# A change to a kernel

A Trainium2 kernel in raw Bass. Each change is traced through the code before it is run; then its result is given, and at the end why.

## The inputs

From the reference program:

~~~python
D_MODEL = 1024
BATCH = 1
SEQ = 256
DEPTH = 2
DEC_BATCH = 8
DEC_SEQ = 4
PAST_LEN = 1024
PAGE_SIZE = 128
HEAD_DIM = 64
ROT_DIM = HEAD_DIM // 4
ROPE_THETA = 500000.0
NORM_EPS = 1e-6
SCALE = HEAD_DIM ** -0.5
NEG_INF = -1e30
TINY = 1e-30
FORCE = 1e9
DIL_PATTERNS = ((128, 1), (512, 4), (2048, 16))
N_DIL = len(DIL_PATTERNS)
A_HEADS = 8
A_KV = 2
A_REP = A_HEADS // A_KV
A_WIDTH = A_HEADS * HEAD_DIM
A_QBLOCK = 128
B_WIDTH = D_MODEL // 2
CONV_W = 3
C_HEADS = 8
C_KV = 2
C_REP = C_HEADS // C_KV
C_WIDTH = C_HEADS * HEAD_DIM
CMP_LEN = 32
CMP_STRIDE = 16
CMP_HIDDEN = 2 * HEAD_DIM
SLC_BLOCK = 64
SLC_TOP = 16
WIN_C = 512
BAND = 128
C_QBLOCK = 64
N_NSA_ROWS = 4
N_BRANCH = 3
IN_NAMES = tuple(n for n, _ in IN_SPLITS)
IN_OFFSETS = tuple(int(v) for v in np.cumsum([w for _, w in IN_SPLITS])[:-1])
N_IN = sum(w for _, w in IN_SPLITS)
kernel_name = 'hybrid_dilated_conv_nsa_decoder_step'
~~~

The reference program's inputs, by name, type and shape:

~~~text
x_prompt: float32 [1, 256, 1024]
x_sample: float32 [8, 4, 1024]
cache_dil1_kv: float32 [2, 8, 128, 2, 2, 64]
cache_dil4_kv: float32 [2, 8, 512, 2, 2, 64]
cache_dil16_kv: float32 [2, 8, 1024, 2, 2, 64]
cache_win_kv: float32 [2, 8, 512, 2, 2, 64]
state_conv: float32 [2, 8, 2, 512]
cache_nsa_kv: float32 [2, 80, 128, 4, 2, 64]
page_table: int32 [8, 8]
norm_g: float32 [2, 1024]
w_in: float32 [2, 1024, 9752]
conv_w: float32 [2, 3, 512]
cmp_pe_k: float32 [2, 32, 64]
cmp_pe_v: float32 [2, 32, 64]
cmp_wk1: float32 [2, 2048, 128]
cmp_wk2: float32 [2, 128, 64]
cmp_wv1: float32 [2, 2048, 128]
cmp_wv2: float32 [2, 128, 64]
w_up_a: float32 [2, 512, 1024]
w_up_b: float32 [2, 512, 1024]
w_up_c: float32 [2, 512, 1024]
w_out: float32 [2, 1024, 1024]
final_norm_g: float32 [1024]
~~~

## The kernel

This version passes the check below. Parts that the changes do not touch are left out, as marked.

~~~python
import concourse.bass as bass
from concourse import mybir
import collections
import itertools
import numpy as np
FP32 = mybir.dt.float32
BF16 = mybir.dt.bfloat16
I32 = mybir.dt.int32
R32 = mybir.dt.float32r
ALU = mybir.AluOpType
ACT = mybir.ActivationFunctionType
AX = mybir.AxisListType
P = 128
D_MODEL = 1024
KT = D_MODEL // P
DEPTH = 2
SEQ = 256
REQ = 8
NEW = 4
NS = REQ * NEW
T = SEQ + NS
PROMPT_STORES = 3
POOL_PAGES = 15
POOL_PAGES_FIRST = 8
NEW_STORES = 3
PAST = 1024
PAGE = 128
PAGES = PAST // PAGE
HD = 64
HALF_ROT = 8
THETA = 500000.0
KV = 2
REP = 4
HEADS = KV * REP
EPS = 1e-6
NEG = -1e30
SCALE = HD ** -0.5
WIDTH = 512
WT = WIDTH // P
CMP_LEN, CMP_STRIDE, SLC = 32, 16, 64
NCP = (SEQ - CMP_LEN) // CMP_STRIDE + 1
NROW = (SEQ // 2 + 16) // 8
POS_ROW = SEQ // 2 // 8
NCS = (PAST - CMP_LEN) // CMP_STRIDE + 1
NBLK = PAST // SLC
NPH = (REQ * PAGES * 5) // 4
D1, D4, D16, WIN = 128, 512, 1024, 512
K16 = D16 // 16 * NEW
HB = 2
RB = REQ // HB
PARTS = (P, P, NS)
TOK0 = (0, P, 2 * P)
G_TOK = 7
KEYED = ("d1", "d4", "d16", "win", "slc")
NK = len(KEYED)
VW = NK * P
VCOL = {n: P * i for i, n in enumerate(KEYED)}
A_TYPES = ("d1", "d4", "d16")
FILLS_BANK = (("A", 0, REP - 1), ("A", 1, REP - 1), ("C", 1, REP - 1))
TILES = [("k", t) for t in KEYED] + [("cmp", 0), ("cmp", 1)] + [("q", t, r) for t in range(4) for r in range(REP)] + \
        [("v", t) for t in KEYED]
V_SLC = TILES.index(("v", "slc"))
V_FIRST, K_SLC = TILES.index(("v", "d1")), TILES.index(("k", "slc"))
RAW_AFTER = {("q", 2, 0): ("k", 0, 1), ("q", 3, 0): ("q", 0, 1), ("v", "d1"): ("q", 1, 1), ("v", "slc"): ("k", 1, 0)}
ROPE_AT = {4: ("k", 0, 0), 5: ("k", 1, 0), 7: ("k", 0, 1)} | {9 + 4 * t + 2 * h: ("q", t, h) for t in range(4) for h in range(2)}
NORM_AT = {10 + 2 * i: i for i in range(KT)}
MIX = P + K16 + 3 * NS
S_MIX, S_WIN = D4, D4 + MIX
S_WNEW = S_WIN + WIN
S_SNEW = S_WNEW + NS
S_SLC = S_SNEW + NS
S_CMP = S_SLC + PAST
S_ALL = S_CMP + 64
MASK_COLS = dict(a=3 * 256, c=256, cmp0=256, cmp1=256, sd4=D4, smix0=MIX, smix1=MIX, swin=WIN,
                 smisc0=P, smisc1=P)
def mask_at():
    at, out = 0, {}
    for name, n in MASK_COLS.items():
        out[name] = (at, at + n)
        at += n
    return out, at
class Now:
    layer = 0
def of_layer(key, layer):
    return (Now.layer if layer is None else layer, key)
class Signal:
    def __init__(self, nc, name, keys, by=1):
        self.sem, self.by, self.name = nc.alloc_semaphore(name), by, name
        self.place = {k: i + 1 for i, k in enumerate(keys)}
        assert len(self.place) == len(keys), name
        self.raised = 0
    def inc(self, key, layer=None):
        self.raised += 1
        assert self.place[of_layer(key, layer)] == self.raised, (self.name, key)
        return self.sem, self.by
    def at(self, key, layer=None):
        return self.sem, self.by * self.place[of_layer(key, layer)]
class Ring:
    def __init__(self, nc, name, keys, n, by=1, parts=lambda key: 1, free=True, first=0, given=(), restart=False,
                 slots=None):
        self.n, self.by, self.keys = n, by, list(keys)
        assert len(set(self.keys)) == len(self.keys), name
        self.full = [nc.alloc_semaphore(f"{name}{b}_full") for b in range(n)]
        self.free = [nc.alloc_semaphore(f"{name}{b}_free") for b in range(n)] if free else None
# ... lines 105 to 115 left out
    def buf(self, key, layer=None):
        return self.slot[of_layer(key, layer)]
    def fill(self, key, layer=None):
        return self.full[self.buf(key, layer)], self.by
    def is_full(self, key, layer=None):
        return self.full[self.buf(key, layer)], self.by * self.fills[of_layer(key, layer)]
    def release(self, key):
        k = of_layer(key, None)
        assert k not in self.released, k
        self.released.add(k)
        return self.free[self.slot[k]], 1
    def is_free(self, key):
        return self.free[self.buf(key)], self.nth[of_layer(key, None)] - 1
    def is_used(self, key, layer=None):
        return self.free[self.buf(key, layer)], self.nth[of_layer(key, layer)]
    def before(self, key):
        return self.last[of_layer(key, None)]
def wait(eng, sem_value):
    if sem_value[1] > 0:
        eng.wait_ge(*sem_value)
def prompt_units():
    return [(br, qt, r) for br in "AC" for qt in range(2) for r in range(REP)]
FEATS = [("za", kt) for kt in range(WT)] + [("zc", kt) for kt in range(WT)] + \
        [(kind, kt) for kt in range(WT) for kind in ("h", "c", "b", "zb")]
def unit_types(u):
    br, qt, _ = u
    if br == "C":
        return [("slc", "win")]
    return [A_TYPES] if qt == 0 else [A_TYPES[0:2], A_TYPES[2:3]]
def unit_chunks(u):
    return [(t, kb) for types in unit_types(u) for t in types for kb in range(u[1] + 1)]
def unit_turns(u):
    pieces = [(i, g) for i in range(len(unit_chunks(u))) for g in range(KV)]
    return [pieces[j:j + 4] for j in range(0, len(pieces), 4)]
def turns_in(u, part):
    n = len(unit_turns(u))
    return range(min(n, 2)) if part == 0 else range(2, n)
def steps(layer):
    out = []
    def splits(item, *quarters):
        return [(kind, item, q) for q in quarters for kind in ("round", "split")]
    def of_tile(kind, n):
        return (kind, ("tok", n // 4) if n < len(TILES) else ("feat", 0), n % 4)
    def tile_splits(*places):
        return [of_tile(kind, n) for n in places for kind in ("round", "split")]
    for i in range(len(TILES)):
        out.append(("proj", i))
        if i == 0:
            out += [of_tile("split", 2), of_tile("round", 3)]
            if layer == 0:
                out += [("square", 3), of_tile("split", 3)] + [("square", z) for z in range(4, KT)]
            else:
                out += [of_tile("split", 3), ("root",), ("rots",)]
        elif i < 4:
            out += tile_splits(*({1: (4,), 2: (5, 6), 3: (7,)}, {1: (4, 5), 2: (6,), 3: (7,)})[layer][i])
        else:
            out += tile_splits(i + 4)
        if (layer, i) == (0, 3):
            out += [("root",), ("rots",)]
        if i == (2 if layer else 5):
            out.append(("rnt",))
        for kind, z in (("nround", i - 1), ("nlow", i - 2), ("norm", i)):
            if z in NORM_AT:
                out.append((kind, NORM_AT[z]))
        if i in ROPE_AT:
            out.append(("rope",) + ROPE_AT[i])
        if i == TILES.index(("cmp", 1)):
            out.append(("pairs",))
    out += [("vturn", 1), ("vturn", 2), ("gc",), ("vturn", 3), ("vturn", 0)]
    units, feats, late = prompt_units(), list(FEATS), []
    def next_feat():
        n = len(FEATS) - len(feats)
        return [("feat",) + feats.pop(0)] + ([("pages", 0)] if n == 20 else [("pages", 1), ("pages", 2)] if n == 23 else [])
    coming = {kind: iter(range(4, len(FEATS))) for kind in ("round", "split")}
    def ahead(kind):
        return [(kind, ("feat", n // 4), n % 4) for n in itertools.islice(coming[kind], 1)]
    tail = lambda i: [("pturn", units[i], 1)] if i >= 0 and len(unit_turns(units[i])) > 2 else []
    pieces = [(hb, kind, bp, lh) for hb in range(HB) for kind in range(2) for bp in range(2) for lh in range(2)]
    begun = iter(pieces)
    begin = lambda: [(kind,) + z for z in itertools.islice(begun, 1) for kind in ("pround", "psplit")]
    w1_split = lambda kind, part: [("wround", kind, part), ("wsplit", kind, part)]
    blocks = {(0, 1): [("gates",)], (10, 0): [("ghid",)],
              (11, 0): [("ghidt",)], (12, 0): [("gkc",)], (13, 0): [("cscore", 0)], (14, 0): [("cturn", 0)],
              (10, 1): w1_split(0, 0), (11, 1): w1_split(0, 1),
              (14, 1): [("cpv", 0), ("gateC", 0)], (15, 0): [("cscore", 1)] + begin(), (15, 1): begin()}
    for i, u in enumerate(units):
        out.append(("score", u, 0))
        if i == 0:
            out.append(("gct",))
        second = (lambda kind: ahead(kind)) if i % 2 else (lambda kind: [])
        out += tail(i - 2) if u[0] == "C" else []
        out += ahead("round") + ahead("split")
        if len(unit_types(u)) == 2:
            out += next_feat() + tail(i - 2) + second("round") + [("score", u, 1)] + second("split") + late
        else:
            out += [("exp", u)] + next_feat() + (tail(i - 2) if u[0] == "A" else []) + second("round") + late + \
                [("scale", u)] + second("split")
        late = []
# ... lines 214 to 228 left out
    def piece():
        z = next(done)
        post = [("hpost",) + z[0:3]] if z[3] and z[0:3] != (1, 1, 1) else []
        return [("hid",) + z] + post + begin()
# ... lines 233 to 242 left out
           [("vc", 0), ("spv", 0, "win"), ("sturn", 1, "d4")] + piece() + \
           [("spv", 1, "d4"), ("sturn", 1, "mix"), ("imp", 0)] + piece() + \
           [("impsum", 0), ("spv", 1, "mix"), ("sturn", 1, "anew")] + piece() + \
           [("spv", 1, "anew"), ("soA", 1)] + piece() + [("kc", 1)] + piece() + \
           [("sgateA", 1), ("sscore", 1, "win")] + piece() + \
           [("sscore", 1, "cmp"), ("sexp", 1, "cmp"), ("sscore", 0, "slc0"), ("sscore", 0, "slc1"), ("sexp", 0, "slc")] + piece()
    out += [("cmpt", 1), ("sturn", 0, "cnew"), ("sscore", 1, "new"), ("hpost", 1, 1, 1), ("sturn", 0, "slc0"), ("imp", 1),
            ("spv", 0, "cnew"), ("vc", 1)] + splits(("gate", 0, 0), 0) + \
           [("sturn", 0, "slc1"), ("sexp", 1, "win"), ("impsum", 1)] + \
           [("sscore", 1, "slc0"), ("sscore", 1, "slc1"), ("sturn", 1, "win"), ("sexp", 1, "slc")] + splits(("gate", 0, 0), 1) + \
           [("gate", 0, 0, 0), ("spv", 1, "win"), ("spv", 0, "slc0")] + splits(("gate", 0, 0), 2) + \
           [("gate", 0, 0, 1), ("spv", 0, "slc1"), ("sturn", 1, "cnew"), ("soC", 0)] + splits(("gate", 0, 0), 3) + \
           [("sturn", 1, "slc0"), ("spv", 1, "cnew"), ("gate", 0, 0, 2), ("sturn", 1, "slc1"), ("sgateC", 0),
            ("osplit", 0), ("spv", 1, "slc0")] + splits(("up", 0, 0), 0, 1) + \
           [("gate", 0, 0, 3), ("spv", 1, "slc1")] + splits(("up", 0, 0), 2, 3) + splits(("gate", 0, 1), 0) + \
# ... lines 258 to 276 left out
def start(layer, i):
    return [(layer, ("start", i))] + [(layer, ("square", i))] * (layer > 0)
def program_steps():
    halves = lambda layer, q: [(layer, (kind, ("tok", 0), q)) for kind in ("round", "split")]
    starts = [start(0, i) for i in range(KT)]
    out = sum(starts[0:4], []) + halves(0, 0) + sum(starts[4:], []) + [(0, ("square", 0))] + halves(0, 1)
    out += [(0, ("square", 1)), (0, ("square", 2)), (0, ("round", ("tok", 0), 2))]
    for layer in range(DEPTH):
        out += steps(layer)
        for i in range(KT):
            out += [(layer, ("down", i // 4, i % 4))] + start(layer + 1, i)[::-1 if layer + 1 == DEPTH else 1]
            if 2 <= i < 6:
                out += [(layer, (kind, ("down", 1), i - 2)) for kind in ("round", "split")]
            elif i == 6 and layer + 1 < DEPTH:
                out += halves(layer + 1, 0) + halves(layer + 1, 1)
            elif i == 7 and layer + 1 < DEPTH:
                out.append((layer + 1, ("round", ("tok", 0), 2)))
    return out + [(DEPTH, ("root",)), (DEPTH, ("spread",))] + [(DEPTH, ("y", i)) for i in range(KT // 2)]
def trunk_program(nc, a, o):
    ALL = program_steps()
    STEPS = [s for layer, s in ALL if layer == 0]
    LAYERS = range(DEPTH)
    UNITS = prompt_units()
    MASK, NMASK = mask_at()
    SBUF_BASE = -(-nc.sbuf_base // 32) * 32
    of = lambda *kinds: [s for s in STEPS if s[0] in kinds]
    all_of = lambda *kinds: [(layer, s) for layer, s in ALL if s[0] in kinds]
    layered = lambda keys: [(layer, k) for layer in LAYERS for k in keys]
    place, row_end = {}, [0]
    def sb(name, shape, dt=FP32):
        place[name] = row_end[0]
        n = int(np.prod(shape[1:])) * (2 if dt == BF16 else 4)
        row_end[0] += -(-n // 32) * 32
        return nc.alloc_sbuf_tensor_at(name, shape, dt, offset=SBUF_BASE + place[name])
    def rounded(name, shape, tail="_r"):
        return nc.alloc_sbuf_tensor_at(name + tail, shape, R32, offset=SBUF_BASE + place[name])
# ... lines 313 to 364 left out
    ROWS = NROW - 1
# ... lines 366 to 370 left out
    PT = sb("PT", [P, 2, 768])
# ... lines 372 to 412 left out
    def col(at, n=1):
        return small[:, at:at + n]
# ... lines 415 to 426 left out
    least, which, hitv, dropv = col(173), col(174), col(176, 16), col(192, 16)
    slcx = col(208, 3)
    sgt = sb("sgt", [P, HB, 3, HEADS])
    ps = [nc.alloc_psum_tensor(f"bank{i}", [P, 512], FP32) for i in range(8)]
    pj_keys = []
    tr_keys, sc_keys, o_keys, pt_keys = [], [], [], []
    for layer, s in ALL:
# ... lines 434 to 454 left out
    PJ = Ring(nc, "proj_bank", pj_keys, 2)
    TR = Ring(nc, "turn_bank", tr_keys, 2)
    SC = Ring(nc, "score_bank", sc_keys, 2)
    O = Ring(nc, "out_bank", o_keys, 2)
    PTR = Ring(nc, "probT", pt_keys, 3, free=False)
# ... lines 460 to 466 left out
    big_keys = [("tok", g) for g in range(G_TOK)] + [("feat", i) for i in range(6)]
    for hb in range(HB):
        big_keys += [("kA", hb), ("win", hb), ("vA", hb)]
    BIG = Ring(nc, "big", layered(big_keys), 3, by=16, free=False, first=2, given=[(0, ("tok", 0))], restart=True)
    gate_keys = [("gate", fh, i) for fh in range(2) for i in range(3)] + [("down", nh) for nh in range(2)]
    up_keys = [("up", fh, i) for fh in range(2) for i in range(3)]
    GW = Ring(nc, "gate_weights", layered(gate_keys), 2, by=16, free=False, restart=True)
    UW = Ring(nc, "up_weights", layered(up_keys), 2, by=16, free=False, restart=True)
    loads = big_keys[0:-3] + [("kA", 1), ("vA", 1), ("win", 1), gate_keys[0]] + up_keys[0:2] + gate_keys[1:2]
    for gk, uk in zip(gate_keys[2:], up_keys[2:]):
        loads += [gk, uk]
    loads += gate_keys[-2:]
    assert sorted(loads) == sorted(big_keys + gate_keys + up_keys)
    def ring_of(k):
        return GW if k in gate_keys else UW if k in up_keys else BIG
    plain = big
    def bigb(k, big=big):
        if k in up_keys:
            return big[2][:, 2048 * UW.buf(k):2048 * (UW.buf(k) + 1)]
        if k == gate_keys[0]:
            return (paged if big is plain else paged_r)[1][:, :]
        return big[ring_of(k).buf(k)][:, :]
    def low(k):
        return bigb(k, big_r)
    def halves_of(k):
        return {(2, UW.buf(k, 0))} if k in up_keys else set() if k == gate_keys[0] else {(ring_of(k).buf(k, 0), h) for h in range(2)}
    def place_used_by(layer, k):
        sooner = [(z, j) for z in range(layer + 1) for j in (loads if z < layer else loads[0:loads.index(k)])]
        latest = {half: [z for z in sooner if half in halves_of(z[1])][-1:] for half in halves_of(k)}
        return sorted({z[0] for z in latest.values() if z}, key=sooner.index)
    split_keys = [k for k in big_keys if k[0] in ("tok", "feat")]
    def high_buf(k):
        return (gate_keys if k in gate_keys else split_keys).index(k) % 2
    def high(k):
        if k in up_keys:
            return kvp_r[:, 1 - UW.buf(k), :]
        return paged_r[high_buf(k)][:, :]
    FIRST_GATE = [qTC_high[:, :], kvp_r[:, 1, 0:1024], kvp_r[:, 0, 0:1024], kvp_r[:, 0, 1024:2048]]
    def high_part(k, q):
        return FIRST_GATE[q] if k == gate_keys[0] else split_part(high(k), k, q)
    def split_part(z, k, q):
        n = z.shape[1] // 4
        return z[:, n * q:n * (q + 1)]
    def high_used_by(layer, k):
        for keys in (gate_keys, up_keys, split_keys):
            if k in keys and keys.index(k) >= 2:
                return layer, keys[keys.index(k) - 2]
        if k in split_keys and layer:
            return layer - 1, gate_keys[-2 + high_buf(k)]
        return None
# ... lines 517 to 519 left out
    PAGE_PLACES = [paged[0], paged[1], big[0], long]
    PAGE_SLOTS = {("cmp", 0, 0): 1, ("cmp", 1, 0): 0, ("cmp", 0, 1): 1, ("cmp", 1, 1): 0, ("slc", 0, 1): 2,
                  ("slc", 0, 0): 1, ("slc", 1, 0): 0, ("slc", 1, 1): 3}
    HALF = RB * PAGES // 2
    def page_share(key, z):
        n = POOL_PAGES_FIRST if key[0:3] == ("cmp", 0, 0) else POOL_PAGES
        return [i for i in range(HALF * key[3], HALF * (key[3] + 1)) if (i % 2 == 0 and i < 2 * n) == (z == 0)]
    PG = [Ring(nc, f"pages_{who}", layered(page_keys), 8, by=16, parts=lambda key, z=z: len(page_share(key, z)),
               free=False, slots=lambda key: 2 * PAGE_SLOTS[key[0:3]] + key[3])
          for z, who in enumerate(("pool", "sp"))]
    def page_parts(piece):
        hb, kind, bp, lh = piece
        low = piece_rows(paged_r[PAGE_SLOTS[("cmp", kind, hb)]], piece)
        high = page_high[PIECES.index(piece) % 2].rearrange("p (m n) -> p m n", m=16)
        return [z.rearrange("p m (l n) -> p m l n", l=4) for z in (high, low)]
    def piece_rows(z, piece):
        _, _, bp, lh = piece
        rows = z[:, 2048 * bp:2048 * (bp + 1)].rearrange("p (m n) -> p m n", m=16)
        return rows[:, :, 64 * lh:64 * (lh + 1)]
    def piece_high(piece):
        return page_high[PIECES.index(piece) % 2].rearrange("p (m n) -> p m n", m=16)
    def pgb(key):
        return PAGE_PLACES[PAGE_SLOTS[key[0:3]]][:, :].rearrange("p (b g n) -> p b g n", b=RB, g=PAGES)
# ... lines 543 to 556 left out
    ROPED = [s[1:] for s in of("rope")]
# ... lines 558 to 567 left out
    HIDDEN = [s[0:4] for s in of("ghidt", "hid") if s[0] == "ghidt" or s[4] == 1]
    PIECES = [s[1:] for s in of("hid")]
    half_done = sig("half_of_hidden_done", [z for z in PIECES if z[3] == 0])
    pages_rounded, pages_split = sig("pages_rounded", PIECES), sig("pages_split", PIECES)
    w1_rounded, w1_split = (sig(n, [s[1:] for s in of("wround")]) for n in ("w1_rounded", "w1_split"))
# ... lines 573 to 585 left out
    dchain = nc.alloc_semaphore("dve_link")
    stored, stored_new = nc.alloc_semaphore("prompt_stored"), nc.alloc_semaphore("new_stored")
    copied = nc.alloc_semaphore("caches_copied")
    x_in = [nc.alloc_semaphore(f"x{i}_in") for i in range(KT // 2)]
    first_in = [nc.alloc_semaphore(f"first_weights{q}_in") for q in range(4)]
    g_in, const_in, late_in = [nc.alloc_semaphore(n) for n in ("norm_g_in", "constants_in", "late_constants_in")]
    x_kept = nc.dram_tensor("x_kept", [P, KT, T], FP32).ap()
    x_stored, x_back = nc.alloc_semaphore("x_stored"), nc.alloc_semaphore("x_back")
    set_up, y_ready, y_out = [nc.alloc_semaphore(n) for n in ("set_up", "y_ready", "y_out")]
    tanhs = [s for s in STEPS if s[0] == "gate" or (s[0] == "feat" and s[1][0] == "z")]
    tanh_slot = {s: i % 4 for i, s in enumerate(tanhs)}
    def tanh_free(s):
        i = tanhs.index(s)
        if i < 4:
            return None
        before = tanhs[i - 4]
        return PJ.is_used(before if before[0] == "feat" else ("up",) + before[1:])
    def pt_full(key):
        return TR.is_used(key + (len(unit_turns(key[1])) - 1,) if key[0] == "pturn" else key)
    def unit_used(u):
        return O.is_full(("o",) + u[0:2]) if u in FILLS_BANK else pv_done.at(("pv", u))
    def pt_used(layer, key):
        if key[2] == "slc1":
            return O.is_full(("o", "s", key[1]), layer)
        return pv_done.at(("spv",) + key[1:], layer)
    def pt_free(key):
        before = PTR.before(key)
        return pt_used(*before) if before else (None, 0)
    def big_used(layer, key):
        kind = key[0]
# ... lines 616 to 626 left out
    def pages_used(layer, key):
        kind, which, hb, h = key
        if kind == "cmp":
            return PJ.is_full(("hid", hb, which, h), layer)
        return O.is_full(("o", "s", hb), layer) if which else SC.is_full(("sscore", hb, "slc1"), layer)
    SROWS = {"d4": (("A",), [(P * c, P) for c in range(4)]),
# ... lines 633 to 638 left out
    SOFT = {"A": (0, 0, S_WIN, "mix"), "cmp": (1, S_CMP, 64, "cmp"), "win": (2, S_WIN, WIN + NS, "new"),
            "slc": (3, S_SNEW, NS + PAST, "slc1")}
    def conv_window(y):
        return y[:, SEQ + 2:SEQ + 2 + 6 * REQ].rearrange("p (b t) -> p b t", t=6)
    CONSTS = [(rot_c[:, :], a["rot_c"]), (rot_s[:, :], a["rot_s"]), (ident[:, :], a["ident"])]
    LATE = [(page_no[:, :], a["page_table"]), (identb[:, :], a["identb"]), (masks[:, :], a["masks"]),
# ... lines 645 to 647 left out
    def page_numbers(queue, z):
        queue.wait_ge(late_in, 16 * len(LATE))
        return [{i: queue.value_load(page_no[0:1, hb * RB * PAGES + i:hb * RB * PAGES + i + 1], min_val=0,
                                     max_val=NPH - 1) for h in range(2) for i in page_share(("cmp", 1 - z, hb, h), z)}
                for hb in range(HB)]
    def load_pages(queue, key, z, numbers):
        kind, which, hb, h = key
        if kind == "cmp" and hb == 0:
            queue.wait_ge(*big_used(Now.layer, split_keys[which - 2]))
        elif key[0:3] == ("slc", 0, 1):
            queue.wait_ge(*big_used(Now.layer, ("kA", 1)))
        elif key[0:3] == ("slc", 1, 1):
            queue.wait_ge(*PJ.is_full(("hid", 1, h, 1)))
        else:
            queue.wait_ge(*pages_used(*PG[z].before(key)))
        for i in page_share(key, z):
            b, g = divmod(i, PAGES)
            src = a["pool"][Now.layer, bass.ds(numbers[hb][i], 1), :, which + 2 * (kind == "slc"), :]
            queue.dma_start(pgb(key)[:, b, g, :], src.rearrange("a p n -> (a p) n")).then_inc(*PG[z].fill(key))
    with nc.Block() as block:
        @block.sync
        def _(sp):
            Now.layer = 0
            def load_x(i):
                sp.dma_start(x[:, 2 * i:2 * i + 2, :], a["x"][:, 2 * i:2 * i + 2, :]).then_inc(x_in[i], 16)
            def load_first(q):
                sp.dma_start(split_part(bigb(("tok", 0)), ("tok", 0), q), split_part(a["w_tok"][0, 0], ("tok", 0), q))\
                    .then_inc(first_in[q], 16)
            load_x(0)
            load_x(1)
            load_first(0)
            sp.wait_ge(x_in[0], 16)
            load_x(2)
            load_x(3)
            for q in range(1, 4):
                load_first(q)
            for dst, src in CONSTS:
                sp.dma_start(dst, src).then_inc(const_in, 16)
            for layer in LAYERS:
                Now.layer = layer
                n_copies = 0
                copies = [(n, b) for n in ("dil1", "dil4", "dil16", "win") for b in range(REQ)]
                def copy_cache(name, b):
                    old, new = a["cache_" + name], o["kept_" + name]
                    n = old.shape[2]
                    src = old[layer, b, NEW:n, :].rearrange("n c -> (n c)").rearrange("(s e) -> s e", s=16)
                    dst = new[layer, b, 0:n - NEW, :].rearrange("n c -> (n c)").rearrange("(s e) -> s e", s=16)
                    sp.dma_start(dst, src).then_inc(copied, 16)
                for key in loads:
                    if (layer, key) == (0, ("feat", 0)):
                        numbers = page_numbers(sp, 1)
                    at_key = {("vA", 0): both("cmp", 0, 0), ("kA", 1): both("cmp", 1, 0), ("vA", 1): both("cmp", 0, 1),
                              ("win", 1): both("cmp", 1, 1),
                              ("gate", 0, 0): both("slc", 0, 1) + both("slc", 0, 0) + [("slc", 1, 1, 0)],
                              ("up", 0, 0): both("slc", 1, 0) + [("slc", 1, 1, 1)]}
                    for page_key in at_key.get(key, []):
                        load_pages(sp, page_key, 1, numbers)
                    if key == ("gate", 0, 0):
                        sp.wait_ge(*pages_used(layer, ("slc", 0, 0, 1)))
                    elif key == ("gate", 0, 2):
                        sp.wait_ge(*pages_used(layer, ("slc", 0, 1, 1)))
                    elif key == ("gate", 1, 0):
                        sp.wait_ge(*PJ.is_full(("hid", 1, 0, 1)))
                        sp.dma_start(x[:, :, :], a["x"] if layer == 0 else x_kept).then_inc(x_back, 16)
                    for user in place_used_by(layer, key):
                        sp.wait_ge(*big_used(*user))
                    if (layer, key) == (0, ("tok", 0)):
                        continue
# ... lines 716 to 730 left out
                    elif kind == "gate":
                        dst, src = buf[:, :], a["w_gate"][layer, key[1], key[2]]
                    elif kind == "up":
                        dst, src = buf, a["w_up"][layer, key[1], key[2]]
                    else:
                        dst, src = buf[:, :], a["w_out"][layer, key[1]]
                    sp.dma_start(dst, src).then_inc(*ring_of(key).fill(key))
                    if kind == "tok":
                        while layer_loads:
                            sp.dma_start(*layer_loads.pop(0)).then_inc(layer_in.sem, 16)
                    if key == ("feat", 5):
                        sp.wait_ge(*SC.is_full(("score", ("A", 1, REP - 1), 1, KV - 1)))
                        sp.dma_start(long[:, :], a["w1"][layer]).then_inc(*w1_in.inc("all"))
                    if n_copies < len(copies) and key not in (("tok", 0), ("tok", 1)):
                        for _ in range(3 if kind == "feat" else 2):
# ... lines 746 to 749 left out
            for i in range(KT // 2):
                sp.wait_ge(y_ready, i + 1)
                sp.dma_start(o["y"][:, 2 * i:2 * i + 2, :], xnT[:, 2 * i:2 * i + 2, :]).then_inc(y_out, 16)
            sp.wait_ge(copied, 16 * DEPTH * len(copies))
            sp.wait_ge(y_out, 16 * (KT // 2))
        @block.gpsimd
        def _(pool):
            pool.wait_ge(*BIG.is_full(("tok", 1), 0))
            for dst, src in LATE:
                pool.dma_start(dst, src).then_inc(late_in, 16)
            numbers = page_numbers(pool, 0)
            def store(dst, src, done=stored_new):
                pool.dma_start(dst, src).then_inc(done, 16)
                return 1
            n_stores, n_new = 0, 0
            for layer, s in ALL:
                Now.layer = layer
                k = s[0]
                if (layer, s) == (1, ("root",)):
                    pool.wait_ge(*PJ.is_used(("down", 1, 3), 0))
                    pool.dma_start(x_kept, x[:, :, :]).then_inc(x_stored, 16)
                elif s == ("rope", "k", 0, 1):
# ... lines 772 to 802 left out
        def _(pe):
            mm = nc.tensor.matmul
            def precise(out, lhs, rhs, n, weights, quarter, ready=None):
                pe.wait_ge(*split_done.at(("split", weights, quarter)))
                for c in range(n):
                    if ready:
                        pe.wait_ge(*ready(c))
                    (lh, ll), (rh, rl) = lhs(c), rhs(c)
                    for i, (l, r) in enumerate(((lh, rh), (lh, rl), (ll, rh))):
                        last = mm(out, l, r, start=(c == 0 and i == 0), stop=(c == n - 1 and i == 2))
                return last
            def parts_of(key, q4):
                n = WT if key in up_keys else KT
                return [z.rearrange("p (k n) -> p k n", k=n) for z in (high_part(key, q4), split_part(low(key), key, q4))]
            def transposes(key, parts):
                wait(pe, TR.is_free(key))
                for i, (out, in_) in enumerate(parts):
                    n = in_.shape[0]
                    last = nc.tensor.transpose(out, in_, ident[0:n, 0:n])
                last.then_inc(*TR.fill(key))
            for layer, s in ALL:
# ... lines 824 to 1041 left out
                    def q(t, b=None):
                        return qblk[:, t, hb, :] if b is None else qblk[:, t, hb, 32 * b:32 * (b + 1)]
                    def mask(name, cols):
                        m0 = MASK[name][0]
                        mm(bank[:, 0:cols], identb[:, :], masks[:, m0:m0 + cols], start=True, stop=False,
                           skip_group_check=True)
                    def add(out, qs, ks):
                        return mm(out, qs, ks, start=False, stop=True, skip_group_check=True)
# ... lines 1050 to 1168 left out
                elif k == "up":
# ... lines 1170 to 1173 left out
                    precise(pj(s)[:, 0:T], lambda c: (wh[:, c, :], wl[:, c, :]),
                            lambda c: (oT_high[i][:, c, :], oT_low[i][:, c, :]), WT, ("up", fh, i), q4)\
                        .then_inc(*PJ.fill(s))
                elif k == "down":
                    _, nh, q4 = s
                    wait(pe, PJ.is_free(s))
                    wh, wl = parts_of(("down", nh), q4)
                    precise(pj(s)[:, 0:T], lambda c: (wh[:, c, :], wl[:, c, :]),
                            lambda c: (m_high[c], m_low[c]), KT, ("down", nh), q4,
                            lambda c: merged.at((c // 4, 2, c % 4))).then_inc(*PJ.fill(s))
        @block.scalar
        def _(act):
# ... lines 1186 to 1188 left out
            for layer, s in ALL:
                Now.layer = layer
                k = s[0]
                if k == "start":
# ... lines 1193 to 1199 left out
                    else:
                        act.wait_ge(*PJ.is_used(("down", i // 4, i % 4), layer - 1))
                    f(xg_high[:, i, :] if layer < DEPTH else xg[:, i, :], x[:, i, :], ACT.Identity,
                      scale=gT[:, layer, i:i + 1]).then_inc(*x_rounded.inc(s))
                elif k == "square":
                    i = s[1]
                    if layer == DEPTH:
                        act.wait_ge(*PJ.is_used(("down", i // 4, i % 4), layer - 1))
                    if i >= 2:
                        act.wait_ge(*summed.at(("square", max(i - 2, 1))))
                    f(squared_x[i % 2][:, 0:T], x[:, i, :], ACT.Square).then_inc(*squared.inc(s))
                elif k == "root":
                    act.wait_ge(*TR.is_full(s))
                    dst, src = (rnB, tr(s)[:, 0:T]) if layer < DEPTH else (rn, tr(s)[:, 0:3])
                    f(dst, src, ACT.Sqrt, bias=eps, scale=1.0 / D_MODEL).then_inc(*TR.release(s))
                elif k == "rnt":
                    act.wait_ge(*TR.is_full(s))
# ... lines 1217 to 1221 left out
                elif k == "proj" and TILES[s[1]][0] != "cmp":
# ... lines 1223 to 1227 left out
                    dst = raw_q[TILES[i][1]][:, TILES[i][2], :] if kind == "q" else raw_k[i // K_SLC][:, i % K_SLC, :] \
                        if kind == "k" else prod[:, :] if i == V_SLC else raw_v[:, i - V_FIRST, :]
                    f(dst, pj(s)[:, 0:T], ACT.Copy, scale=SCALE if kind == "q" else 1.0).then_inc(*PJ.release(s))
                elif k == "vturn":
                    act.wait_ge(*TR.is_full(s))
# ... lines 1233 to 1240 left out
                        f(v_prompt[:, j - 1, 0:512] if j < 3 else v_new[:, 0:512], tr(s)[0:PARTS[j - 1], :], ACT.Identity,
                          scale=rn[0:PARTS[j - 1], j - 1:j]).then_inc(*TR.release(s))
                elif k == "round":
                    item, q = s[1:]
                    if (layer, item) == (0, ("tok", 0)):
                        act.wait_ge(first_in[q], 16)
                    else:
                        act.wait_ge(*ring_of(item).is_full(item))
                    if high_used_by(layer, item):
                        act.wait_ge(*big_used(*high_used_by(layer, item)))
                    if item == ("gate", 0, 0):
                        act.wait_ge(*(PJ.is_full(("hid", 1, 1, 1)), PJ.is_full(("hid", 1, 1, 1)),
                                      PJ.is_full(("vc", 1)), hid_done.at(("hid", 1, 1, 1)))[q])
                    elif item == ("gate", 0, 1):
                        act.wait_ge(*PJ.is_full(("gate", 0, 0, 3)))
                    elif item == ("up", 0, 0):
                        act.wait_ge(*(PJ.is_full(("gate", 0, 0, 1)) if q < 2 else pv_done.at(("spv", 1, "cnew"))))
                        if q == 2:
                            act.wait_ge(stored_new, 16 * NEW_STORES * (layer + 1))
                    elif item == ("up", 0, 1):
                        act.wait_ge(*PJ.is_full(("gate", 0, 0, 3)))
                    f(high_part(item, q), split_part(bigb(item), item, q), ACT.Copy)\
                        .then_inc(*high_done.inc(s))
# ... lines 1264 to 1401 left out
        def _(dve):
# ... lines 1403 to 1409 left out
            def link(ins):
                n_link[0] += 1
                ins.then_inc(dchain, 1)
                dve.wait_ge(dchain, n_link[0])
            def split(high, low, full):
                link(v.tensor_copy(high, full))
                return v.tensor_tensor(low, full, high.bitcast(FP32), ALU.subtract)
            SWAP = [i ^ HALF_ROT if i < 2 * HALF_ROT else i for i in range(32)]
            def turn_pairs(part, turned):
                n = part.shape[1]
                cos, sin = (rot_n[:, z, :].unsqueeze(1).to_broadcast([P, n, T]) for z in range(2))
                link(v.stream_shuffle(turned, part, SWAP))
                v.tensor_tensor(turned, turned, sin, ALU.mult)
                link(v.tensor_tensor(part, part, cos, ALU.mult))
                return part, turned
            a_mask, c_mask = [masks[:, MASK[z][0]:MASK[z][1]].rearrange("p (t n) -> p t n", n=256) for z in "ac"]
            def masked_max(out, scores, mask, nk, top):
                out, scores = (z.rearrange("p (t n) -> p t n", n=nk) for z in (out, scores))
                return v.tensor_tensor_reduce(out, scores, mask, 1.0, -3e38, ALU.add, ALU.max, top)
            for layer, s in ALL:
# ... lines 1430 to 1654 left out
                elif k == "wsplit":
# ... lines 1656 to 1658 left out
                    v.tensor_tensor(w1_low[:, at:at + 1024], long[:, at:at + 1024], W1_HIGH[kind][part].bitcast(FP32),
                                    ALU.subtract).then_inc(*w1_split.inc(s[1:]))
                elif k == "psplit":
                    hb, kind = s[1:3]
# ... lines 1663 to 1666 left out
                elif k == "hpost":
# ... lines 1668 to 1680 left out
                    dve.wait_ge(*hid_tanh.at(key))
                    if hb:
                        dve.wait_ge(*PJ.is_full(("vc" if kind else "kc", 0)))
                    by_g = lambda z: z.rearrange("p (g n) -> p g n", g=KV)
                    v.scalar_tensor_tensor(by_g(hid[kind])[:, :, P * bp:P * (bp + 1)], by_g(hidt), 1.0, by_g(hidp),
                                           ALU.add, ALU.mult).then_inc(*hid_done.inc(key))
                elif k in ("gkc", "kc"):
                    who = "p" if k == "gkc" else s[1]
                    dve.wait_ge(*PJ.is_used(s))
                    dve.wait_ge(*(roped.at(("q", 3, 1)) if who == "p" else kc_done.at("p" if who == 0 else 0)))
                    n = NCP if k == "gkc" else 256
                    part, turned = kcr[:, 0:n], kct[:, 0:n]
                    by_block = lambda z: z.rearrange("p (b n) -> p b n", n=min(n, 64))
                    cos, sin = (z[:, 0:min(n, 64)].unsqueeze(1).to_broadcast([P, max(n // 64, 1), min(n, 64)])
                                for z in (blk_c, blk_s))
                    link(v.stream_shuffle(turned, part, SWAP))
                    v.tensor_tensor(by_block(turned), by_block(turned), sin, ALU.mult)
                    link(v.tensor_tensor(by_block(part), by_block(part), cos, ALU.mult))
                    if k == "gkc":
                        for g in range(KV):
                            rows = slice(HD * g, HD * (g + 1))
                            last = v.tensor_tensor(kcz[rows, g, 0:NCP], part[rows, :], turned[rows, :], ALU.add)
                    else:
                        last = v.tensor_tensor(kcT[s[1]], by_block(part), by_block(turned), ALU.add)
                    last.then_inc(*kc_done.inc(who))
                elif k == "gates":
                    dve.wait_ge(*PJ.is_full(s))
# ... lines 1708 to 1733 left out
                elif k == "sexp":
                    _, hb, what = s
                    i, c0, n, scores = SOFT[what]
                    dve.wait_ge(*SC.is_used(("sscore", hb, scores)))
                    if what == "slc":
                        dve.wait_ge(*SC.is_used(("sscore", hb, "new")))
                        dve.wait_ge(*SC.is_used(("sscore", hb, "slc0")))
                        link(v.tensor_reduce(slcx[:, 2:3], srow[:, S_SNEW:S_SNEW + NS], AX.X, ALU.max))
                        v.tensor_reduce(smx[:, i:i + 1], slcx, AX.X, ALU.max, negate=True).then_inc(*smaxed.inc((hb, what)))
# ... lines 1743 to 1840 left out
def constants():
# ... lines 1842 to 1845 left out
    def rot(pos):
        ang = pos.astype(f)[:, None] * inv[None, :]
        cos, sin = np.cos(ang).astype(f), np.sin(ang).astype(f)
        return np.concatenate([cos, cos], 1), np.concatenate([-sin, sin], 1)
# ... lines 1850 to 1864 left out
    key = rb * 1000 + rg * 100 + rt
# ... lines 1866 to 1882 left out
    for qt in range(2):
        ok = (CMP_STRIDE * n + CMP_LEN - 1 <= row[:, None] + P * qt) & (n < NCP)
        m["cmp%d" % qt] = np.tile(ok, (1, HEADS))
# ... lines 1886 to 1903 left out
SPLITS = dict(q_a=3 * WIDTH, k_a=384, v_a=384, z_a=WIDTH, h_b=WIDTH, b_b=WIDTH, c_b=WIDTH, z_b=WIDTH, q_c=WIDTH,
              kv_c=768, g_c=24, z_c=WIDTH, g_merge=3 * D_MODEL)
def tiles(w, n):
    d, kk, cols = w.shape
    m = min(n, P)
    return np.ascontiguousarray(w.reshape(d, kk // P, P, cols // n, n // m, m).transpose(0, 3, 2, 4, 1, 5)
                                .reshape(d, cols // n, P, kk // P * n))
def layouts(x_prompt, x_sample, cache_dil1_kv, cache_dil4_kv, cache_dil16_kv, cache_win_kv, state_conv, cache_nsa_kv,
            page_table, norm_g, w_in, conv_w, cmp_pe_k, cmp_pe_v, cmp_wk1, cmp_wk2, cmp_wv1, cmp_wv2, w_up_a, w_up_b,
            w_up_c, w_out, final_norm_g):
    A = {}
    D = DEPTH
# ... lines 1916 to 1921 left out
    def by_rep(w):
        return w.reshape(D, D_MODEL, KV, REP, HD).transpose(0, 1, 3, 2, 4).reshape(D, D_MODEL, WIDTH)
# ... lines 1924 to 1955 left out
    def keys(*ks):
        z = np.concatenate(ks, 2).reshape(D, HB, RB, -1, P)
        return z.transpose(0, 1, 4, 2, 3)
    def values(*vs):
        z = np.concatenate(vs, 2).reshape(D, HB, RB, -1, P, P)
        return z.transpose(0, 1, 4, 2, 3, 5).reshape(D, HB, P, RB, -1)
# ... lines 1962 to 1974 left out
OUTS = {"y": (P, KT, T), "conv_state_out": (DEPTH, P, WT, 2 + 2 * REQ), "keys_prompt": (DEPTH, P, NK, SEQ),
# ... lines 1976 to 1979 left out
def kernel(**inputs):
# ... lines 1981 to 1986 left out
    a = {k[3:]: nc.dram_tensor(k, v.shape, mybir.dt.from_np(v.dtype), kind="ExternalInput").ap()
         for k, v in arrays.items()}
    o = {k: nc.dram_tensor("out_" + k, shape, FP32, kind="ExternalOutput").ap() for k, shape in OUTS.items()}
# ... lines 1990 to 2000 left out
    def rows(*zs):
        z = np.stack(zs, 2)
        return z.reshape(DEPTH, z.shape[1], len(zs), KV, HD)
# ... lines 2004 to 2006 left out
        new = z[:, SEQ:].reshape(DEPTH, REQ, NEW, 2, KV, HD)
# ... lines 2008 to 2015 left out
~~~

## The check

Each version is built for the chip and then run in the instruction-level simulator with its race detector on. The run must end, and the outputs must be finite and agree with the reference within bounds. A version can fail by a data race, a semaphore race, a deadlock, NaN or inf, wrong values, a read of memory that it has not written, or a refusal by the build. The simulator fills memory that was never written with NaN and refuses most reads of bytes that still belong to an earlier tile.

## Change 1, to the kernel above

~~~diff
--- before.py
+++ after.py
@@ -169,13 +169,14 @@
         elif i < 4:
             out += tile_splits(*({1: (4,), 2: (5, 6), 3: (7,)}, {1: (4, 5), 2: (6,), 3: (7,)})[layer][i])
         else:
-            out += tile_splits(i + 4)
+            last_low = [("nlow", KT - 1)] if NORM_AT.get(i - 2) == KT - 1 else []
+            out += last_low + tile_splits(i + 4)
         if (layer, i) == (0, 3):
             out += [("root",), ("rots",)]
         if i == (2 if layer else 5):
             out.append(("rnt",))
         for kind, z in (("nround", i - 1), ("nlow", i - 2), ("norm", i)):
-            if z in NORM_AT:
+            if z in NORM_AT and (kind, NORM_AT[z]) not in out:
                 out.append((kind, NORM_AT[z]))
         if i in ROPE_AT:
             out.append(("rope",) + ROPE_AT[i])
@@ -196,7 +197,6 @@
     w1_split = lambda kind, part: [("wround", kind, part), ("wsplit", kind, part)]
     blocks = {(0, 1): [("gates",)], (10, 0): [("ghid",)],
               (11, 0): [("ghidt",)], (12, 0): [("gkc",)], (13, 0): [("cscore", 0)], (14, 0): [("cturn", 0)],
-              (10, 1): w1_split(0, 0), (11, 1): w1_split(0, 1),
               (14, 1): [("cpv", 0), ("gateC", 0)], (15, 0): [("cscore", 1)] + begin(), (15, 1): begin()}
     for i, u in enumerate(units):
         out.append(("score", u, 0))
@@ -204,7 +204,7 @@
             out.append(("gct",))
         second = (lambda kind: ahead(kind)) if i % 2 else (lambda kind: [])
         out += tail(i - 2) if u[0] == "C" else []
-        out += ahead("round") + ahead("split")
+        out += ahead("round") + ahead("split") + {12: w1_split(0, 0), 13: [("gkcr",)], 15: w1_split(0, 1)}.get(i, [])
         if len(unit_types(u)) == 2:
             out += next_feat() + tail(i - 2) + second("round") + [("score", u, 1)] + second("split") + late
         else:
@@ -246,9 +246,8 @@
            [("spv", 1, "anew"), ("soA", 1)] + piece() + [("kc", 1)] + piece() + \
            [("sgateA", 1), ("sscore", 1, "win")] + piece() + \
            [("sscore", 1, "cmp"), ("sexp", 1, "cmp"), ("sscore", 0, "slc0"), ("sscore", 0, "slc1"), ("sexp", 0, "slc")] + piece()
-    out += [("cmpt", 1), ("sturn", 0, "cnew"), ("sscore", 1, "new"), ("hpost", 1, 1, 1), ("sturn", 0, "slc0"), ("imp", 1),
-            ("spv", 0, "cnew"), ("vc", 1)] + splits(("gate", 0, 0), 0) + \
-           [("sturn", 0, "slc1"), ("sexp", 1, "win"), ("impsum", 1)] + \
+    out += [("cmpt", 1), ("sturn", 0, "cnew"), ("sscore", 1, "new"), ("hpost", 1, 1, 1), ("sturn", 0, "slc0"), ("sexp", 1, "win"),
+            ("imp", 1), ("spv", 0, "cnew"), ("vc", 1), ("sturn", 0, "slc1"), ("impsum", 1)] + splits(("gate", 0, 0), 0) + \
            [("sscore", 1, "slc0"), ("sscore", 1, "slc1"), ("sturn", 1, "win"), ("sexp", 1, "slc")] + splits(("gate", 0, 0), 1) + \
            [("gate", 0, 0, 0), ("spv", 1, "win"), ("spv", 0, "slc0")] + splits(("gate", 0, 0), 2) + \
            [("gate", 0, 0, 1), ("spv", 0, "slc1"), ("sturn", 1, "cnew"), ("soC", 0)] + splits(("gate", 0, 0), 3) + \
@@ -284,13 +283,11 @@
     for layer in range(DEPTH):
         out += steps(layer)
         for i in range(KT):
-            out += [(layer, ("down", i // 4, i % 4))] + start(layer + 1, i)[::-1 if layer + 1 == DEPTH else 1]
-            if 2 <= i < 6:
-                out += [(layer, (kind, ("down", 1), i - 2)) for kind in ("round", "split")]
-            elif i == 6 and layer + 1 < DEPTH:
-                out += halves(layer + 1, 0) + halves(layer + 1, 1)
-            elif i == 7 and layer + 1 < DEPTH:
-                out.append((layer + 1, ("round", ("tok", 0), 2)))
+            early = {i: [(layer, (kind, ("down", 1), i - 1)) for kind in ("round", "split")] for i in range(1, 5)}
+            if layer + 1 < DEPTH:
+                early |= {5: halves(layer + 1, 0), 6: halves(layer + 1, 1), 7: [(layer + 1, ("round", ("tok", 0), 2))]}
+            out += early.get(i, [])[0:1] + [(layer, ("down", i // 4, i % 4))]
+            out += start(layer + 1, i)[::-1 if layer + 1 == DEPTH else 1] + early.get(i, [])[1:2]
     return out + [(DEPTH, ("root",)), (DEPTH, ("spread",))] + [(DEPTH, ("y", i)) for i in range(KT // 2)]
 def trunk_program(nc, a, o):
     ALL = program_steps()
@@ -470,7 +467,7 @@
     BIG = Ring(nc, "big", layered(big_keys), 3, by=16, free=False, first=2, given=[(0, ("tok", 0))], restart=True)
     gate_keys = [("gate", fh, i) for fh in range(2) for i in range(3)] + [("down", nh) for nh in range(2)]
     up_keys = [("up", fh, i) for fh in range(2) for i in range(3)]
-    GW = Ring(nc, "gate_weights", layered(gate_keys), 2, by=16, free=False, restart=True)
+    GW = Ring(nc, "gate_weights", layered(gate_keys), 2, by=16, parts=lambda key: key != gate_keys[0], free=False, restart=True)
     UW = Ring(nc, "up_weights", layered(up_keys), 2, by=16, free=False, restart=True)
     loads = big_keys[0:-3] + [("kA", 1), ("vA", 1), ("win", 1), gate_keys[0]] + up_keys[0:2] + gate_keys[1:2]
     for gk, uk in zip(gate_keys[2:], up_keys[2:]):
@@ -589,6 +586,8 @@
     x_in = [nc.alloc_semaphore(f"x{i}_in") for i in range(KT // 2)]
     first_in = [nc.alloc_semaphore(f"first_weights{q}_in") for q in range(4)]
     g_in, const_in, late_in = [nc.alloc_semaphore(n) for n in ("norm_g_in", "constants_in", "late_constants_in")]
+    FIRST = gate_keys[0]
+    first_half_in = [nc.alloc_semaphore(f"half_{i}_of_first_gate_in") for i in range(2)]
     x_kept = nc.dram_tensor("x_kept", [P, KT, T], FP32).ap()
     x_stored, x_back = nc.alloc_semaphore("x_stored"), nc.alloc_semaphore("x_back")
     set_up, y_ready, y_out = [nc.alloc_semaphore(n) for n in ("set_up", "y_ready", "y_out")]
@@ -702,6 +701,9 @@
                               ("up", 0, 0): both("slc", 1, 0) + [("slc", 1, 1, 1)]}
                     for page_key in at_key.get(key, []):
                         load_pages(sp, page_key, 1, numbers)
+                        if page_key == ("slc", 1, 0, 0):
+                            sp.dma_start(bigb(FIRST)[:, 2048:4096], a["w_gate"][layer, 0, 0][:, 2048:4096])\
+                                .then_inc(first_half_in[1], 16)
                     if key == ("gate", 0, 0):
                         sp.wait_ge(*pages_used(layer, ("slc", 0, 0, 1)))
                     elif key == ("gate", 0, 2):
@@ -734,7 +736,10 @@
                         dst, src = buf, a["w_up"][layer, key[1], key[2]]
                     else:
                         dst, src = buf[:, :], a["w_out"][layer, key[1]]
-                    sp.dma_start(dst, src).then_inc(*ring_of(key).fill(key))
+                    if key == FIRST:
+                        sp.dma_start(dst[:, 0:2048], src[:, 0:2048]).then_inc(first_half_in[0], 16)
+                    else:
+                        sp.dma_start(dst, src).then_inc(*ring_of(key).fill(key))
                     if kind == "tok":
                         while layer_loads:
                             sp.dma_start(*layer_loads.pop(0)).then_inc(layer_in.sem, 16)
@@ -1244,6 +1249,8 @@
                     item, q = s[1:]
                     if (layer, item) == (0, ("tok", 0)):
                         act.wait_ge(first_in[q], 16)
+                    elif item == FIRST:
+                        act.wait_ge(first_half_in[q // 2], 16 * (layer + 1))
                     else:
                         act.wait_ge(*ring_of(item).is_full(item))
                     if high_used_by(layer, item):
@@ -1684,11 +1691,11 @@
                     by_g = lambda z: z.rearrange("p (g n) -> p g n", g=KV)
                     v.scalar_tensor_tensor(by_g(hid[kind])[:, :, P * bp:P * (bp + 1)], by_g(hidt), 1.0, by_g(hidp),
                                            ALU.add, ALU.mult).then_inc(*hid_done.inc(key))
-                elif k in ("gkc", "kc"):
-                    who = "p" if k == "gkc" else s[1]
-                    dve.wait_ge(*PJ.is_used(s))
+                elif k in ("gkcr", "kc"):
+                    who = "p" if k == "gkcr" else s[1]
+                    dve.wait_ge(*PJ.is_used(("gkc",) if who == "p" else s))
                     dve.wait_ge(*(roped.at(("q", 3, 1)) if who == "p" else kc_done.at("p" if who == 0 else 0)))
-                    n = NCP if k == "gkc" else 256
+                    n = NCP if k == "gkcr" else 256
                     part, turned = kcr[:, 0:n], kct[:, 0:n]
                     by_block = lambda z: z.rearrange("p (b n) -> p b n", n=min(n, 64))
                     cos, sin = (z[:, 0:min(n, 64)].unsqueeze(1).to_broadcast([P, max(n // 64, 1), min(n, 64)])
@@ -1696,7 +1703,7 @@
                     link(v.stream_shuffle(turned, part, SWAP))
                     v.tensor_tensor(by_block(turned), by_block(turned), sin, ALU.mult)
                     link(v.tensor_tensor(by_block(part), by_block(part), cos, ALU.mult))
-                    if k == "gkc":
+                    if k == "gkcr":
                         for g in range(KV):
                             rows = slice(HD * g, HD * (g + 1))
                             last = v.tensor_tensor(kcz[rows, g, 0:NCP], part[rows, :], turned[rows, :], ALU.add)
~~~

### Trace

1. The diff, hunk by hunk.
- `steps`: `("nlow", 7)` goes ahead of one `tile_splits`, with a duplicate filter.
- `blocks`: kind-0 `w1_split` entries leave blocks 10 and 11.
- Unit loop: `w1_split(0,0)` at i=12, new step `("gkcr",)` at 13, `w1_split(0,1)` at 15.
- Tail: `("sexp",1,"win")`, `("sturn",0,"slc1")` and `("impsum",1)` move up.
- `program_steps`: `("down",1)` and next-layer `("tok",0)` rounds and splits are one `down` step earlier; each round now stands before the `down`.
- GW ring: `parts` is 0 for `("gate",0,0)`.
- Two semaphores `first_half_in`; SP loads that weight in two halves; ACT waits per half.
- DVE: the rotary arithmetic runs under `gkcr` instead of `gkc`.

2. `nlow`. `NORM_AT` maps 10+2j to j, so j=7 sits at 24. `TILES` has 5+2+16+5 = 28 entries. At i=24 the norm is emitted, at i=25 `nround` 7, at i=26 `last_low` puts `nlow` 7 before `tile_splits(30)`. The generic loop at i=26 would emit it again; `not in out` stops that. Each j still has one `nround` before its `nlow`. For i=10 to 25 the condition is false and nothing moves.

3. W1 splitting. Does any reader of `W1_HIGH[0]` or `w1_low` come before the new places? Printed `piece()` calls stand after the unit loop, while `w1_split(0,1)` is at i=15 inside it. `w1_rounded` and `w1_split` take their key order from `of("wround")`, so the counts follow the moved steps. `wsplit` writes over columns of the `long` area; moving it later only gives `ghid` at (10,0) more time. The later overwrite of `long` by `("slc",1,1)` waits for `("hid",1,h,1)`. The waits in the `wround` branch are left out and are not guessed at.

4. `gkcr`. The ACT evacuation still runs under `gkc` in block (12,0). DVE waits `PJ.is_used(("gkc",))`, which is the old `s`. `who`, `n` and the final `if k == "gkcr"` are all renamed, so `kcz` is still written for g=0 and 1 and `kc_done.inc("p")` is raised. The key list of `kc_done` is left out; the increments stay p, 0, 1. Is it early enough? `("cscore",0)` is in block (13,0), and `gkcr` stands in the early line of unit 13. DVE can wait only for things already issued by then, among them `("gkc",)` from unit 12. `kcr` is next used by `("kc",0)`, after the units, and that DVE branch waits `kc_done.at("p")`. No cycle is visible.

5. Tail order. New run: cnew turn, `sscore 1 new`, `hpost`, `sturn 0 slc0`, `sexp 1 win`, `imp 1`, `spv 0 cnew`, `vc 1`, `sturn 0 slc1`, `impsum 1`, gate split 0. `sexp 1 win` waits `SC.is_used(("sscore",1,"new"))`, two steps of work earlier. Its columns are S_WIN to S_WIN+WIN+NS = S_SNEW, so it does not touch the batch-0 slc columns that `slc0` and `slc1` turns still read. The shared new columns were already given up by `sturn 0 cnew` before `sscore 1 new`. The probT order cnew, slc0, slc1 is the same. Gate round q=2 waits `PJ.is_full(("vc",1))`, still earlier.

6. `down` steps. Trips: i=1 takes q=0, i=4 takes q=3; `("down",1,3)` runs at i=7, `("down",1,0)` at i=4 after the split at i=1. Could ACT block on a round placed before `down`? The high half is `paged_r[1]` (index 7 % 2), last used by `("gate",1,2)`, finished before any `down`. The SP load of `("down",1)` waits for the same place's earlier user.

7. Next layer: q0 at i=5, q1 at 6, round q2 at 7. `high_used_by(1, ("tok",0))` gives `(0, ("down",0))`, whose last matmul is at i=3, before i=5. The data place is BIG slot 2 (`first=2`, `restart`), otherwise used by the `up` weights, which are done. Rounds stay in the order down1 q0..3, tok0 q0..2, and splits likewise, so `Signal.inc` assertions keep their order. For the last layer `early` has no entry at 5, 6 or 7, and `.get(i, [])` handles it. At 7 the list has one item, so `[1:2]` is empty.

8. Split load, ranges. `bigb(FIRST)` is `paged[1]`, 4096 columns; quarters are 1024, so q//2 matches columns 0:2048 and 2048:4096. Both sides of each DMA are [128, 2048] fp32, SBUF and DRAM, legal on SP.

9. Who holds `paged[1]` columns 2048:4096 when half 1 is written? Slot 1 last held `("slc",0,0)`; its h=1 covers b=2,3, those same columns. SP waited `pages_used(layer, ("slc",0,0,1))`, that is `SC.is_full(("sscore",0,"slc1"))`, at key `("gate",0,0)`. `loads` puts that key before `("up",0,0)`, where half 1 is issued, so the same queue has already passed the wait. PE matmuls complete in program order by the Trainium skill's tensor page, so `slc0` reads are done too. The next writer of that buffer as a high half is the `("gate",0,1)` round, behind `PJ.is_full(("gate",0,0,3))`, which needs q=3 split first.

10. Can half 1 come too late and lock up? SP first loads `("slc",1,0,0)`, whose slot 0 was held by `("cmp",1,1,0)`: wait for `PJ.is_full(("hid",1,1,0))`. PE reaches that before the gate matmuls, and it does not need the gate weights. `("slc",1,0,1)` comes after the half is issued. Beside `PJ.is_full(("vc",1))`, ACT round q=2 waits only for this half. No cycle.

11. Semaphore values. Each half semaphore gets one DMA a layer: 16, then 32; ACT waits `16 * (layer + 1)`. Two DMAs in flight on one semaphore would be the hazard of the DMA page in the Trainium skill; here layer 1's DMA stands behind layer-1 page waits, which need layer-1 compute after the layer-0 rounds. GW: `parts` receives the inner key, as `page_share(key, z)` requires for PG. Slot 0 then counts `("gate",0,2)` as its first fill at 16, matching one increment. Every printed reader of FIRST goes through the new `elif`. The total of semaphores cannot be formed; two are added.

12. Weighing. No fault is found in the printed lines. The riskiest new access is the half-1 DMA into `paged[1][:, 2048:4096]`; `sp.wait_ge(*pages_used(layer, ("slc", 0, 0, 1)))`, passed earlier on the same queue, closes it. What remains open is the unseen `wround` and `gkc` waits and aliases. The forecast is a pass.

Verdict before the run: it passes the check (chance of passing: 82 in 100).

### Result

The version passed the check.

## Why change 1 passed

A near version failed with a semaphore race:

~~~text
SemaphoreRace: SP (I-1326) increments semaphore 122:gate_weights0_full from 16 to 32 and is not ordered after Activation (I-13126)'s wait for it >= 16, which can be met by SP (I-1225) (incremented it to 16) and also by this update: on hardware the wait may pass after either.
~~~

From that version to this one:

~~~diff
--- before.py
+++ after.py
@@ -468,5 +468,5 @@
     gate_keys = [("gate", fh, i) for fh in range(2) for i in range(3)] + [("down", nh) for nh in range(2)]
     up_keys = [("up", fh, i) for fh in range(2) for i in range(3)]
-    GW = Ring(nc, "gate_weights", layered(gate_keys), 2, by=16, free=False, restart=True)
+    GW = Ring(nc, "gate_weights", layered(gate_keys), 2, by=16, parts=lambda key: key != gate_keys[0], free=False, restart=True)
     UW = Ring(nc, "up_weights", layered(up_keys), 2, by=16, free=False, restart=True)
     loads = big_keys[0:-3] + [("kA", 1), ("vA", 1), ("win", 1), gate_keys[0]] + up_keys[0:2] + gate_keys[1:2]
@@ -587,5 +587,6 @@
     first_in = [nc.alloc_semaphore(f"first_weights{q}_in") for q in range(4)]
     g_in, const_in, late_in = [nc.alloc_semaphore(n) for n in ("norm_g_in", "constants_in", "late_constants_in")]
-    FIRST, first_half_in = gate_keys[0], nc.alloc_semaphore("first_half_of_first_gate_in")
+    FIRST = gate_keys[0]
+    first_half_in = [nc.alloc_semaphore(f"half_{i}_of_first_gate_in") for i in range(2)]
     x_kept = nc.dram_tensor("x_kept", [P, KT, T], FP32).ap()
     x_stored, x_back = nc.alloc_semaphore("x_stored"), nc.alloc_semaphore("x_back")
@@ -703,5 +704,5 @@
                         if page_key == ("slc", 1, 0, 0):
                             sp.dma_start(bigb(FIRST)[:, 2048:4096], a["w_gate"][layer, 0, 0][:, 2048:4096])\
-                                .then_inc(*GW.fill(FIRST))
+                                .then_inc(first_half_in[1], 16)
                     if key == ("gate", 0, 0):
                         sp.wait_ge(*pages_used(layer, ("slc", 0, 0, 1)))
@@ -737,5 +738,5 @@
                         dst, src = buf[:, :], a["w_out"][layer, key[1]]
                     if key == FIRST:
-                        sp.dma_start(dst[:, 0:2048], src[:, 0:2048]).then_inc(first_half_in, 16)
+                        sp.dma_start(dst[:, 0:2048], src[:, 0:2048]).then_inc(first_half_in[0], 16)
                     else:
                         sp.dma_start(dst, src).then_inc(*ring_of(key).fill(key))
@@ -1249,6 +1250,6 @@
                     if (layer, item) == (0, ("tok", 0)):
                         act.wait_ge(first_in[q], 16)
-                    elif item == FIRST and q < 2:
-                        act.wait_ge(first_half_in, 16 * (layer + 1))
+                    elif item == FIRST:
+                        act.wait_ge(first_half_in[q // 2], 16 * (layer + 1))
                     else:
                         act.wait_ge(*ring_of(item).is_full(item))
~~~

The place most easily broken is the completion count of the first gate weight. In the near version its second half raised `GW.fill(FIRST)`, and only q=2 and q=3 waited through `ring_of(item).is_full(item)`. The message says Activation's wait for `gate_weights0_full` >= 16 could be met by SP I-1225 or by SP I-1326, which raises it to 32. Likely these are FIRST's second half and the load of `("gate", 0, 2)`.

That load waits for `pages_used(layer, ("slc", 0, 1, 1))`, which is `SC.is_full(("sscore", 1, "slc1"))`, since `which` is 0 and `hb` is 1. That PE step stands ahead of every `("gate", 0, 0, q)` step, so this wait does not need round q=2. `halves_of` gives FIRST an empty set, so `place_used_by` adds no wait for it. In the kernel before the change, q=0 and q=1 waited on the same count ahead of q=2; what ordered the later load after those waits, or after the increment that they counted, cannot be settled from the printed lines, since the body of `big_used` is left out.

The passing version gives each half its own semaphore, waited at `16 * (layer + 1)`, and `parts=lambda key: key != gate_keys[0]` takes FIRST out of the GW count. Each half semaphore rises once a layer, and the layer-1 rise stands behind layer-1 page waits. The rule is that no increment ordered neither after a wait nor after the increments that the wait counts may also meet it.

The trace in hindsight. The forecast was right. Step 11 decided it: one DMA a layer on each half semaphore, values 16 then 32, and slot 0 of GW first filled by `("gate", 0, 2)` at 16. It never asked whether that later load could meet ACT's wait for FIRST, the race the near version had; its own argument covers only the two layers of the new semaphores. Step 12 named the data write into `paged[1]` as the riskiest access instead. One statement in step 1 is false: not every next-layer `("tok", 0)` round and split moved one `down` step earlier. The split of q=1 stays after the `down` at i=6; step 7 gives the places rightly, and the forecast does not depend on it. Steps 3, 4, 7 and 11 lean on left-out lines (the `wround` and `ghid` branches, the key list of `kc_done`, the `Ring` constructor). The pass settles the open `wround` and `gkc` waits for the simulator; the chip was not run.

To carry over. When a load is split or its completion moved, check for each remaining wait on a shared ring semaphore whether the slot's next fill is ordered after that wait or after the fills that it counts, above all when a tile counted in the ring lives in another buffer and an earlier wait on the same count has been removed.
